# A change to a kernel

A Trainium2 kernel in raw Bass. Each change is traced through the code before it is run; then its result is given, and at the end why.

## The inputs

From the reference program:

~~~python
D_MODEL = 1024
BATCH = 1
SEQ = 256
DEPTH = 2
N_MIXERS = 2
N_HEADS = 16
HEAD_DIM = 64
NSA_KV_GROUPS = 4
NSA_Q_PER_GROUP = N_HEADS // NSA_KV_GROUPS
CMP_BLOCK = 32
CMP_STRIDE = 16
CMP_HIDDEN = 256
SEL_BLOCK = 64
SEL_TOPK = 16
SEL_Q_CHUNK = 64
WINDOW = 512
Q_BLOCK = 128
NUM_BUCKETS = 32
MAX_DISTANCE = 128
D_FF = 2816
RMS_EPS = 1e-6
NEG_INF = -1e30
FORCED_SCORE = 1e9
Q_DIM = N_HEADS * HEAD_DIM
KV_DIM = NSA_KV_GROUPS * HEAD_DIM
NSA_IN_DIM = Q_DIM + 6 * KV_DIM + 3 * N_HEADS
FOX_IN_DIM = 3 * Q_DIM + N_HEADS
N_NSA_LAYERS = (DEPTH + 1) // 2
N_FOX_LAYERS = DEPTH // 2
kernel_name = "nsa_fox_macaron_sandwich_hybrid"
_drawn_inputs = setup_inputs
def setup_inputs(seed: int = 0) -> dict:
    key = jax.random.key(seed)
    ks = jax.random.split(key, 16)
    nrm = lambda k, shape, fan_in: jax.random.normal(k, shape, jnp.float32) * (fan_in ** -0.5)
    dh = HEAD_DIM
    return {
        "x": jax.random.normal(ks[0], (BATCH, SEQ, D_MODEL), jnp.float32),
        "norm_g": 1.0 + 0.05 * jax.random.normal(ks[1], (DEPTH, 6, D_MODEL), jnp.float32),
        "ffn_w_gate": nrm(ks[2], (DEPTH, 2, D_MODEL, D_FF), D_MODEL),
        "ffn_w_up": nrm(ks[3], (DEPTH, 2, D_MODEL, D_FF), D_MODEL),
        "ffn_w_down": nrm(ks[4], (DEPTH, 2, D_FF, D_MODEL), D_FF),
        "rel_bias": 0.5 * jax.random.normal(ks[5], (NUM_BUCKETS, N_HEADS), jnp.float32),
        "nsa_w_in": nrm(ks[6], (N_NSA_LAYERS, D_MODEL, NSA_IN_DIM), D_MODEL),
        "nsa_cmp_pe": 0.1 * jax.random.normal(ks[7], (N_NSA_LAYERS, 2, CMP_BLOCK, dh), jnp.float32),
        "nsa_cmp_w1": nrm(ks[8], (N_NSA_LAYERS, 2, CMP_BLOCK * dh, CMP_HIDDEN), CMP_BLOCK * dh),
        "nsa_cmp_b1": 0.01 * jax.random.normal(ks[9], (N_NSA_LAYERS, 2, CMP_HIDDEN), jnp.float32),
        "nsa_cmp_w2": nrm(ks[10], (N_NSA_LAYERS, 2, CMP_HIDDEN, dh), CMP_HIDDEN),
        "nsa_w_out": nrm(ks[11], (N_NSA_LAYERS, Q_DIM, D_MODEL), Q_DIM),
        "fox_w_in": nrm(ks[12], (N_FOX_LAYERS, D_MODEL, FOX_IN_DIM), D_MODEL),
        "fox_b_f": 2.0 + 0.1 * jax.random.normal(ks[13], (N_FOX_LAYERS, N_HEADS), jnp.float32),
        "fox_w_out": nrm(ks[14], (N_FOX_LAYERS, Q_DIM, D_MODEL), Q_DIM),
    }
def setup_inputs(seed=0):
    import zlib
    import numpy as np
    out = dict(_drawn_inputs(seed))
    spreads = {}
    factors = {'nsa_cmp_b1': 6.62, 'fox_b_f': 30.544}
    for name, (base, spread) in spreads.items():
        noise = np.random.default_rng([zlib.crc32(name.encode()), seed]).standard_normal(out[name].shape)
        drawn = base * np.exp(spread * noise) if base else spread * noise
        out[name] = __import__('jax').numpy.asarray(drawn.astype(out[name].dtype))
    for name, factor in factors.items():
        out[name] = (out[name] * factor).astype(out[name].dtype)
    return out
~~~

## The kernel

This version passes the check below. Parts that the changes do not touch are left out, as marked.

~~~python
from contextlib import ExitStack
import numpy as np
import concourse.bass as bass
from concourse import mybir
F32 = mybir.dt.float32
F32R = mybir.dt.float32r
ALU = mybir.AluOpType
ACT = mybir.ActivationFunctionType
AX = mybir.AxisListType
P = 128
D = 1024
S = 256
KT = D // P
TT = S // P
FF = 2816
UC = 256
NCH = FF // UC
H = 16
DH = 64
G = 4
CB, CS = 32, 16
NC = (S - CB) // CS + 1
CP = 32
HID = 256
NB = 32
NEG = -1e30
EPS = 1e-6
RING = 3
IDLE_START, IDLE_BOUNDARY = 8, 7
LAG = 3
PB = LAG + 1
SCORES = S + P
KINDS = ["ffn", "nsa", "ffn", "ffn", "fox", "ffn"]
UNITS = {"ffn": 3 * NCH, "nsa": 14, "fox": 16}
U0 = [sum(UNITS[k] for k in KINDS[:s]) for s in range(len(KINDS))]
NUNITS = sum(UNITS[k] for k in KINDS)
NSUB = len(KINDS)
FFN_OF = {0: 0, 2: 1, 3: 2, 5: 3}
WHICH = [(0, 0), None, (0, 1), (1, 0), None, (1, 1)]
NORM = [(0, 0), (0, 2), (0, 4), (1, 0), (1, 2), (1, 4)]
C_ID, C_J, C_MASK, C_VALID, C_A1, C_A2, C_R, C_NEG, C_SEL = 0, 128, 256, 512, 514, 530, 546, 548, 564
C_END = 564 + P
GWC = 48 + 2 * H
def t5_bucket(rel):
    n = np.maximum(rel, 0)
    nf = np.maximum(n, 1).astype(np.float32)
    large = 16 + (np.log(nf / np.float32(16)) / np.float32(np.log(8.0)) * np.float32(16)).astype(np.int32)
    return np.where(n < 16, n, np.minimum(large, NB - 1))
# ... lines 49 to 64 left out
    def onehot(rel):
        o = np.zeros((NB + 1, len(rel)), np.float32)
        o[np.where(rel < 0, NB, t5_bucket(rel)), np.arange(len(rel))] = 1.0
        return o
    return c, onehot(S - 1 - np.arange(SCORES))
def trunk(nc, x, norm_g, w_gate, w_up, w_down, rel_bias, nsa_in, cmp_pe, cmp_w1, cmp_b1, cmp_w2,
          nsa_out, fox_in, fox_bf, fox_out, consts, onehots, out, scratch):
    with ExitStack() as ctx:
        def sb(name, shape, dt=F32):
            return ctx.enter_context(nc.sbuf_tensor(name, shape, dt))
        def sem(name):
            return ctx.enter_context(nc.semaphore(name))
        raw = sb("raw", [P, RING, 2048])
        whi = sb("whi", [P, RING, 2048], F32R)
        wlo = sb("wlo", [P, RING, 2048], F32R)
        res = sb("res", [P, TT, D])
        xhi = sb("xhi", [P, KT, S], F32R)
        xlo = sb("xlo", [P, KT, S], F32R)
        hhi = sb("hhi", [P, 2, S], F32R)
        hlo = sb("hlo", [P, 2, S], F32R)
        work = sb("work", [P, 4 * SCORES])
        silu_sb = work[:, 0:512]
        prod_sb = work[:, 512:1024]
        g_pre = sb("g_pre", [P, D])
        g_post = sb("g_post", [P, D])
        normed = sb("normed", [P, TT, D])
        prob = [v.rearrange("p (a n) -> p a n", a=2) for v in
                (work[:, 0:2 * SCORES], work[:, 2 * SCORES:4 * SCORES], normed[:, 0, 0:2 * SCORES], normed[:, 1, 0:2 * SCORES])]
        big = sb("big", [P, 4096])
        skew = big[:, :].rearrange("p (h n) -> p h n", h=H)
        w1 = big[:, :].rearrange("p (k n) -> p k n", k=16)
        kF = big[:, 0:2048].rearrange("p (k n) -> p k n", k=KT)
        vF = big[:, 2048:4096].rearrange("p (t n) -> p t n", t=TT)
        bias = sb("bias", [P, H, S])
        kcv = work[:, 0:1024].rearrange("p (r g t) -> p r g t", r=2, g=2)
        kN = sb("kN", [P, 2, 2, S])
# ... lines 101 to 125 left out
        smallT = sb("smallT", [P, 36])
        vrev = sb("vrev", [H, SCORES])
# ... lines 128 to 150 left out
        ps = ctx.enter_context(nc.psum_tensor("ps", [P, 8, 512], F32))
        ident = cst[:, C_ID:C_ID + P]
        YB, GB, UB, OB, MB = 0, 4, 5, 6, 7
        raw_in = [sem(f"raw_in{i}") for i in range(RING)]
        w_hi, w_lo, unit_done = sem("w_hi"), sem("w_lo"), sem("unit_done")
        res_in = [sem("res0_in"), sem("res1_in")]
        ident_in, first_hi = sem("ident_in"), sem("first_hi")
        second_hi = sem("second_hi")
        cst_in, gw_in, small_in = sem("cst_in"), sem("gw_in"), sem("small_in")
        tab_in, oh_in, w2_in, bf_in = sem("tab_in"), sem("oh_in"), sem("w2_in"), sem("bf_in")
        gpre_in, gpost_in = sem("gpre_in"), sem("gpost_in")
        half_set = sem("half_set")
        sumsq, mean_ready, rstd_ready = sem("sumsq"), sem("mean_ready"), sem("rstd_ready")
        y_ready, yg_ready, res_ready, normed_ready = (
            sem("y_ready"), sem("yg_ready"), sem("res_ready"), sem("normed_ready"))
        res_half, half_sumsq, half_mean = sem("res_half"), sem("half_sumsq"), sem("half_mean")
        xT_ready, xhi_ready, xlo_ready = sem("xT_ready"), sem("xhi_ready"), sem("xlo_ready")
        silu_ready, prod_ready, hhi_ready, hlo_ready = sem("silu_ready"), sem("prod_ready"), sem("hhi_ready"), sem("hlo_ready")
        prodT_mm = sem("prodT_mm")
        ghi_ready, glo_ready = sem("ghi_ready"), sem("glo_ready")
        pre_mm, pre_evac = sem("pre_mm"), sem("pre_evac")
        vrev_out, skew_in = sem("vrev_out"), sem("skew_in")
        bias_mm, bias_ready = sem("bias_mm"), sem("bias_ready")
        proj_ready = sem("proj_ready")
        w1_in = [sem("w1k_in"), sem("w1v_in")]
        pairs_in = [sem("pairsk_in"), sem("pairsv_in")]
        kx_in = sem("kx_in")
        gates_mm, gate_exp, gate_step, gate_ready, gateT_mm = sem("gates_mm"), sem("gate_exp"), sem("gate_step"), sem("gate_ready"), sem("gateT_mm")
        kcmp_zero = sem("kcmp_zero")
        flat_ready, hid_mm, hid_ready, hidR_zero, hidR_ready = sem("flat_ready"), sem("hid_mm"), sem("hid_ready"), sem("hidR_zero"), sem("hidR_ready")
        cmp_mm, cmp_ready = sem("cmp_mm"), sem("cmp_ready")
        sc_mm, sc_step, sc_logits, sc_exp = sem("sc_mm"), sem("sc_step"), sem("sc_logits"), sem("sc_exp")
# ... lines 183 to 193 left out
        STAGES = {"nsa": H, "fox": H // 2}
        def norm_index(s, post, t):
            if s == 0 and not post:
                return t
            if s == NSUB - 1 and post:
                return 4 * s + 2 + t
            return (4 * s + 2 + 2 * t) if post else (4 * s - 1 + 2 * t)
        def G_(u0, c):
            return u0 if isinstance(c, int) and c == 0 else u0 - 1 + 3 * c
        def wait_output(engine, s, t):
            if t == 0:
                engine.wait_ge(y_ready, s + 1)
            else:
                engine.wait_ge(unit_done, U0[s] + UNITS[KINDS[s]])
        block = ctx.enter_context(nc.Block())
        @block.sync
        def _(sp):
            def load(u, uses, view, src):
                if not (isinstance(u, int) and u < RING):
                    sp.wait_ge(w_lo, u - RING + 1)
                dst = raw[:, view[0], :].rearrange("p (a n) -> p a n", a=view[1])
                sp.dma_start(dst, src).then_inc(raw_in[view[0]], 16)
            def load_cols(u, slot, w, c0):
                load(u, None, (slot, KT), w[:, bass.ds(c0, UC)].rearrange("(k p) n -> p k n", p=P))
            def load_rows(u, slot, w, r0):
                load(u, None, (slot, 2), w[bass.ds(r0, UC), :].rearrange("(k p) n -> p k n", p=P))
            def load_small():
                sp.dma_start(cst[:, P:C_END], consts[:, P:C_END]).then_inc(cst_in, 16)
                sp.dma_start(pairs[0:NB + 1, 0:SCORES], onehots).then_inc(oh_in, 16)
                sp.dma_start(tab[0:NB, :], rel_bias).then_inc(tab_in, 16)
                sp.dma_start(tab[NB:NB + 1, :], consts[NB:NB + 1, C_NEG:C_NEG + H]).then_inc(tab_in, 16)
# ... lines 225 to 233 left out
            def load_x(t):
                sp.dma_start(res[:, t, :], x[0, t * P:(t + 1) * P, :]).then_inc(res_in[t], 16)
# ... lines 236 to 283 left out
            def between_sublayers(s):
                for t in range(TT):
                    rstd_of(s, 1, t)
                    if s + 1 < NSUB:
                        rstd_of(s + 1, 0, t)
            def load_gain(s, post):
                i, n = NORM[s]
                dst, signal = (g_post, gpost_in) if post else (g_pre, gpre_in)
                if s > 0:
                    pool.wait_ge(yg_ready if post else normed_ready, TT * s if post else 2 * TT * s)
                pool.dma_start(dst[:, :], bass.AP(norm_g.tensor, (i * 6 + n + post) * D, [[0, P], [1, D]])).then_inc(signal, 16)
            def scale_probs(n):
                b = n % PB
                pool.wait_ge(fac_ready, n + 1)
                for a in range(2):
                    for t, (c0, c1) in enumerate(((0, P), (P, SCORES))):
                        p_ = prob[b][:, a, c0:c1]
                        last = nc.gpsimd.tensor_scalar(p_, p_, fac[:, b, a, t:t + 1], 1.0, ALU.mult, ALU.mult)
                last.then_inc(prob_ready, 1)
# ... lines 303 to 318 left out
            def pair_tokens(kv):
                pool.wait_ge(proj_ready, kv + 3)
                if kv:
                    pool.wait_ge(flat_ready, 1)
                for a in range(2):
                    src = kcv[64 * a:64 * a + 64, kv, :, :]
                    pool.dma_start(pairsv[0:64, a:G:2, :], src).then_inc(pairs_in[kv], 16)
                    pool.dma_start(pairsv[64:128, a:G:2, 0:S - 1], src[:, :, 1:S]).then_inc(pairs_in[kv], 16)
# ... lines 327 to 356 left out
        def _(act):
            def hi(u, slot, uses):
                act.wait_ge(raw_in[slot], 16 * uses)
                if not (isinstance(u, int) and u < RING):
                    act.wait_ge(unit_done, u - RING + 1)
                nc.scalar.activation(whi[:, slot, :], raw[:, slot, :], ACT.Copy).then_inc(w_hi, 1)
            def hi_static(u):
                if u < NUNITS:
                    hi(u, u % RING, u // RING + 1)
            def square(s, post, t):
                i = norm_index(s, post, t)
                if post:
                    src = ps[:, YB + 2 * t:YB + 2 * t + 2, :]
                    wait_output(act, s, t)
                elif s == 0:
                    src = res[:, t, :].rearrange("p (a n) -> p a n", a=2)
                    act.wait_ge(res_in[t], 16)
                if i >= 1:
                    act.wait_ge(sumsq, i)
                if not post and s > 0:
                    j = TT * (s - 1) + t
                    act.wait_ge(res_half, j + 1)
                    nc.scalar.activation(ps[:, OB, :], res[:, t, 0:512], ACT.Square, accum_out=ss_half[:, j:j + 1]).then_inc(half_sumsq, 1)
                    act.wait_ge(res_ready, j + 1)
                    nc.scalar.activation(ps[:, MB, :], res[:, t, 512:1024], ACT.Square, accum_out=ss[:, i:i + 1]).then_inc(sumsq, 1)
                    return
                nc.scalar.activation(ps[:, OB:OB + 2, :], src, ACT.Square, accum_out=ss[:, i:i + 1]).then_inc(sumsq, 1)
            def split_x(s, t):
                for b in range(2):
                    i = 4 * s + 2 * t + b
                    act.wait_ge(xT_ready, i + 1)
                    src = ps[:, GB + 2 * t + b, :].rearrange("p (k n) -> p k n", k=4)
                    nc.scalar.activation(xhi[:, 4 * b:4 * b + 4, t * P:(t + 1) * P], src, ACT.Copy).then_inc(xhi_ready, 1)
            def silu(f, u0, c, first=False):
                act.wait_ge(unit_done, G_(u0, c) + 1)
                if not (isinstance(c, int) and c == 0 and f == 0):
                    act.wait_ge(prod_ready, NCH * f + c)
                nc.scalar.activation(silu_sb, ps[:, GB, :], ACT.Silu).then_inc(silu_ready, 1)
            def hidden_hi(f, c, dst=hhi):
                if isinstance(c, int) and c == 0:
                    act.wait_ge(prodT_mm, f + 1)
                    src = ps[:, MB, :]
                else:
                    act.wait_ge(prod_ready, NCH * f + c + 1)
                    src = prod_sb
                nc.scalar.activation(dst[:, 0:2, :], src.rearrange("p (a n) -> p a n", a=2), ACT.Copy).then_inc(hhi_ready, 1)
            def ffn(s):
                f, u0 = FFN_OF[s], U0[s]
                def chunk(c):
                    r = u0 // RING + c
                    dyn = not isinstance(c, int)
                    def split(k):
                        if dyn or u0 + 3 * c + k < NUNITS:
                            hi(u0 + k + 3 * c, (u0 + k) % RING, (u0 + k) // RING + 1 + c)
                    hidden_hi(f, c - 1)
                    split(1)
                    silu(f, u0, c)
                    split(2)
                    split(3)
                hi_static(u0 + 2)
                silu(f, u0, 0)
                hi_static(u0 + 3)
                chunk(1)
                if s == 0:
                    act.wait_ge(gw_in, 16 * 3)
                    nc.scalar.activation(ghi[:, :, :], gw, ACT.Copy).then_inc(ghi_ready, 1)
                    chunk(2)
                    chunk(3)
                    for k in range(8):
                        act.wait_ge(bias_mm, k + 1)
                        nc.scalar.activation(bias[:, 2 * k:2 * k + 2, :], ps[:, OB + k % 2, :].rearrange("p (a n) -> p a n", a=2),
                                             ACT.Copy).then_inc(bias_ready, 1)
                with act.Fori(4 if s == 0 else 2, NCH - 1) as c:
                    chunk(c)
                hidden_hi(f, NCH - 2)
                hi_static(u0 + 31)
                silu(f, u0, NCH - 1)
                hi_static(u0 + 32)
                hidden_hi(f, NCH - 1, xhi)
                hi_static(u0 + 33)
            def attend(kind, out_unit):
                n0, p0, N = STAGE0[kind], PAIR0[kind], STAGES[kind]
                per = 2 if kind == "nsa" else 1
                def exps(n):
                    b = n % PB
                    act.wait_ge(logits_ready, n + 1)
                    for a in range(2):
                        for t, (c0, c1) in enumerate(((0, P), (P, SCORES))):
                            p_ = prob[b][:, a, c0:c1]
                            last = nc.scalar.activation(p_, p_, ACT.Exp, bias=nmax[:, b, a, t:t + 1], scale=-1.0,
                                                        accum_out=ssum[:, b, a, t:t + 1])
                    last.then_inc(exp_done, 1)
                def heads_hi(k):
                    act.wait_ge(heads_mm, n0 + per * (k + 1))
                    nc.scalar.activation(xhi[:, k, :], ps[:, OB + k % 2, 0:S], ACT.Copy).then_inc(ohi_ready, 1)
                for i in range(N + LAG + 2):
                    if i >= LAG + 2 and (i - LAG - 1) % per == 0:
                        heads_hi((i - LAG - 1) // per - 1)
                    if i < N:
                        exps(n0 + i)
                    if i in (N, N + 2):
                        hi_static(out_unit + (i - N) // 2)
            act.dma_start(ident, consts[:, C_ID:C_ID + P]).then_inc(ident_in, 16)
            square(0, 0, 0)
            act.wait_ge(raw_in[0], 16)
            for cols, signal in ((slice(0, 1024), first_hi), (slice(1024, 2048), w_hi)):
                nc.scalar.activation(whi[:, 0, cols], raw[:, 0, cols], ACT.Copy).then_inc(signal, 1)
            split_x(0, 0)
            square(0, 0, 1)
            hi_static(1)
            split_x(0, 1)
            for s, kind in enumerate(KINDS):
# ... lines 469 to 471 left out
                else:
                    nproj = 10 if kind == "nsa" else 12
                    def evacuate(k):
                        act.wait_ge(unit_done, u0 + k + 1)
                        src = ps[:, GB + k % 2, :].rearrange("p (a n) -> p a n", a=2)
                        scale = 1.0
# ... lines 478 to 484 left out
                        else:
# ... lines 486 to 490 left out
                            return
                        nc.scalar.activation(dst, src, ACT.Copy, scale=scale).then_inc(proj_ready, 1)
                    hi_static(u0 + 2)
                    for k in range(1, nproj):
# ... lines 495 to 508 left out
                        if kind == "fox" and k == 3:
                            act.wait_ge(f_step, 2)
                            nc.scalar.activation(fT[:, 2, :], fT[:, 1, :], ACT.Exp, scale=-1.0).then_inc(f_exp, 1)
                            act.wait_ge(f_exp, 1)
                            nc.scalar.activation(fT[:, 3, :], fT[:, 2, :], ACT.Ln, bias=1.0).then_inc(f_ln, 1)
                    evacuate(nproj - 1)
                    if kind == "nsa":
                        act.wait_ge(sc_logits, 1)
                        nc.scalar.activation(sc[:, :, :, :], sc[:, :, :, :], ACT.Exp).then_inc(sc_exp, 1)
                    attend(kind, u0 + nproj + 2)
# ... lines 519 to 521 left out
                if s + 1 < NSUB:
                    u = U0[s + 1] + 1
                    act.wait_ge(raw_in[u % RING], 16 * (u // RING + 1))
                    act.wait_ge(unit_done, u - RING + 1)
                    nc.scalar.activation(whi[:, u % RING, 0:1024], raw[:, u % RING, 0:1024], ACT.Copy).then_inc(second_hi, 1)
                    square(s + 1, 0, 0)
                    nc.scalar.activation(whi[:, u % RING, 1024:2048], raw[:, u % RING, 1024:2048], ACT.Copy).then_inc(w_hi, 1)
                square(s, 1, 1)
                if s + 1 < NSUB:
# ... lines 531 to 534 left out
        def _(dve):
            def lo(u, slot):
                dve.wait_ge(w_hi, u + 1)
                nc.vector.tensor_tensor(wlo[:, slot, :], raw[:, slot, :], whi[:, slot, :].bitcast(F32), ALU.subtract).then_inc(w_lo, 1)
            def lo_static(u):
                if u < NUNITS:
                    lo(u, u % RING)
            def gain_output(s, t):
                if t == 0:
                    dve.wait_ge(gpost_in, 16 * (s + 1))
                wait_output(dve, s, t)
                dve.wait_ge(sumsq, norm_index(s, 1, t) + 1)
                nc.vector.tensor_tensor(normed[:, t, :].rearrange("p (a n) -> p a n", a=2), ps[:, YB + 2 * t:YB + 2 * t + 2, :],
                                        g_post[:, :].rearrange("p (a n) -> p a n", a=2), ALU.mult).then_inc(yg_ready, 1)
            def add_output(s, t):
                i = norm_index(s, 1, t)
                dve.wait_ge(yg_ready, TT * s + t + 1)
                dve.wait_ge(rstd_ready, i + 1)
                for cols, signal in ((slice(0, 512), res_half), (slice(512, 1024), res_ready)):
                    nc.vector.scalar_tensor_tensor(res[:, t, cols], normed[:, t, cols], rstd[:, i:i + 1], res[:, t, cols],
                                                   ALU.mult, ALU.add).then_inc(signal, 1)
            def norm_input(s, t):
                i = norm_index(s, 0, t)
                if t == 0:
                    dve.wait_ge(gpre_in, 16 * (s + 1))
                dve.wait_ge(res_in[t] if s == 0 else res_ready, 16 if s == 0 else TT * (s - 1) + t + 1)
                dve.wait_ge(rstd_ready, i + 1)
                for cols in (slice(0, 512), slice(512, 1024)):
                    nc.vector.scalar_tensor_tensor(normed[:, t, cols], res[:, t, cols], rstd[:, i:i + 1], g_pre[:, cols],
                                                   ALU.mult, ALU.mult).then_inc(normed_ready, 1)
            def split_x(s, t):
                for b in range(2):
                    dve.wait_ge(xhi_ready, 4 * s + 2 * t + b + 1)
                    src = ps[:, GB + 2 * t + b, :].rearrange("p (k n) -> p k n", k=4)
                    at = (slice(None), slice(4 * b, 4 * b + 4), slice(t * P, (t + 1) * P))
                    nc.vector.tensor_tensor(xlo[at], src, xhi[at].bitcast(F32), ALU.subtract).then_inc(xlo_ready, 1)
            def hidden(f, u0, c, hi_=hhi, lo_=hlo, done=None):
                dve.wait_ge(unit_done, done or u0 + 2 + 3 * c)
                dve.wait_ge(silu_ready, NCH * f + c + 1)
                if not (isinstance(c, int) and c == 0 and f == 0):
                    dve.wait_ge(hlo_ready, NCH * f + c)
                nc.vector.tensor_tensor(prod_sb, silu_sb, ps[:, UB, :], ALU.mult).then_inc(prod_ready, 1)
                dve.wait_ge(hhi_ready, NCH * f + c + 1)
                src = ps[:, MB, :] if isinstance(c, int) and c == 0 else prod_sb
                nc.vector.tensor_tensor(lo_[:, 0:2, :], src.rearrange("p (a n) -> p a n", a=2), hi_[:, 0:2, :].bitcast(F32),
                                        ALU.subtract).then_inc(hlo_ready, 1)
            def ffn(s):
                f, u0 = FFN_OF[s], U0[s]
                def chunk(c):
                    hidden(f, u0, c - 1)
                    for k in (1, 2, 3):
                        if not isinstance(c, int) or u0 + 3 * c + k < NUNITS:
                            lo(u0 + k + 3 * c, (u0 + k) % RING)
                lo_static(u0 + 2)
                lo_static(u0 + 3)
                chunk(1)
                if s == 0:
                    dve.wait_ge(ghi_ready, 1)
                    nc.vector.tensor_tensor(glo[:, :, :], gw, ghi[:, :, :].bitcast(F32), ALU.subtract).then_inc(glo_ready, 1)
                    dve.wait_ge(pre_mm, 1)
                    nc.vector.tensor_copy(smallT[:, :], ps[:, MB, 0:36])
                    nc.vector.tensor_copy(vrev[:, :], ps[0:H, MB, 64:64 + SCORES]).then_inc(pre_evac, 1)
                    chunk(2)
                    chunk(3)
                with dve.Fori(4 if s == 0 else 2, NCH - 1) as c:
                    chunk(c)
                hidden(f, u0, NCH - 2)
                for k in (31, 32):
                    lo_static(u0 + k)
                hidden(f, u0, NCH - 1, xhi, xlo, u0 + 31)
                lo_static(u0 + 33)
            def attend(kind, out_unit, after_logits):
                n0, p0, N = STAGE0[kind], PAIR0[kind], STAGES[kind]
                per = 2 if kind == "nsa" else 1
                mask = cst[:, C_MASK:C_MASK + S]
                def logits(n):
                    b = n % PB
                    dve.wait_ge(scores_mm, n + 1)
                    if n >= PB:
                        dve.wait_ge(probT_mm, n - PB + 1)
                    for a in range(2):
                        for t, (c0, c1) in enumerate(((0, P), (P, SCORES))):
                            j0 = P if t == 0 else 0
                            add = bias[:, n, j0:S] if kind == "nsa" else mask[:, j0:S]
                            last = nc.vector.tensor_tensor_reduce(
                                out=prob[b][:, a, c0:c1], in0=ps[:, 2 * (n % 2) + a, c0:c1], in1=add, scale=-1.0, scalar=3e38,
                                op0=ALU.add, op1=ALU.min, accum_out=nmax[:, b, a, t:t + 1])
                    last.then_inc(logits_ready, 1)
                def factors(n):
                    b = n % PB
                    dve.wait_ge(exp_done, n + 1)
                    if kind == "nsa":
                        nc.vector.reciprocal(rsum[:, b], ssum[:, b]).then_inc(rsum_ready, 1)
                        dve.wait_ge(rsum_ready, n + 1)
                        g_ = gate[:, :, 16 + n:48:16].rearrange("p t a -> p a t")
                        nc.vector.tensor_tensor(fac[:, b], rsum[:, b], g_, ALU.mult).then_inc(fac_ready, 1)
                    else:
                        nc.vector.reciprocal(fac[:, b], ssum[:, b]).then_inc(fac_ready, 1)
                def probs_T(n):
                    b = n % 2
                    dve.wait_ge(probT_mm, n + 1)
                    if n >= 2:
                        dve.wait_ge(heads_mm, n - 1)
                    nc.vector.tensor_copy(probT[:, b], ps[:, GB:GB + 2, 0:SCORES]).then_inc(probT_ready, 1)
                def heads_lo(k):
                    dve.wait_ge(ohi_ready, p0 + k + 1)
                    nc.vector.tensor_tensor(xlo[:, k, :], ps[:, OB + k % 2, 0:S], xhi[:, k, :].bitcast(F32),
                                            ALU.subtract).then_inc(olo_ready, 1)
                for i in range(N + LAG + 2):
                    if i < N:
                        logits(n0 + i)
                    if i in after_logits:
                        after_logits[i]()
                    if i == N:
                        factors(n0 + i - 1)
                        lo_static(out_unit)
                    if i == N + 3:
                        lo_static(out_unit + 1)
                    if LAG <= i < N + LAG:
                        probs_T(n0 + i - LAG)
                    if 1 <= i < N:
                        factors(n0 + i - 1)
                    if i >= LAG + 2 and (i - LAG - 1) % per == 0:
                        heads_lo((i - LAG - 1) // per - 1)
# ... lines 659 to 661 left out
            dve.wait_ge(w_hi, 1)
            nc.vector.tensor_tensor(wlo[:, 0, 1024:2048], raw[:, 0, 1024:2048], whi[:, 0, 1024:2048].bitcast(F32), ALU.subtract).then_inc(w_lo, 1)
            split_x(0, 0)
            norm_input(0, 1)
            lo_static(1)
            split_x(0, 1)
            for s, kind in enumerate(KINDS):
# ... lines 669 to 671 left out
                else:
# ... lines 673 to 751 left out
                        def spread(v):
                            return bass.AP(v[:, :, :].tensor, v[:, :, :].offset, [list(v[:, :, :].ap[0]), [1, TT * H], [0, NC]])
                        nc.vector.tensor_tensor(s3, s3, spread(cmx), ALU.subtract).then_inc(sc_logits, 1)
                    def compressed_probs():
                        dve.wait_ge(sc_exp, 1)
                        nc.vector.tensor_reduce(csum[:, :, :].rearrange("p t h -> p (t h)"), s3, AX.X, ALU.add).then_inc(sc_step, 1)
                        dve.wait_ge(sc_step, 3)
                        nc.vector.reciprocal(cfac[:, :, :], csum[:, :, :]).then_inc(sc_step, 1)
# ... lines 760 to 765 left out
                        dve.wait_ge(probc_zero, 1)
                        nc.vector.tensor_tensor(probc.rearrange("p t h c -> p (t h) c")[:, :, 0:NC], s3, spread(cfac), ALU.mult).then_inc(probc_ready, 1)
                    def compressed_transposed():
                        for t in range(TT):
                            dve.wait_ge(probcT_mm, t + 1)
                            nc.vector.tensor_copy(probcT[:, :, t * P:(t + 1) * P],
                                                  ps[:, MB - t, :].rearrange("p (g n) -> p g n", g=G)).then_inc(probcT_ready, 1)
                    attend(kind, u0 + nproj + 2, {0: compressed_probs, 2: compressed_transposed} if kind == "nsa" else {})
                    for k in range(2, 3):
# ... lines 775 to 778 left out
                if more:
# ... lines 780 to 787 left out
                    nc.vector.tensor_tensor(wlo[:, u % RING, 1024:2048], raw[:, u % RING, 1024:2048], whi[:, u % RING, 1024:2048].bitcast(F32),
                                            ALU.subtract).then_inc(w_lo, 1)
                if more:
                    norm_input(s + 1, 1)
# ... lines 792 to 796 left out
        def _(pe):
            def mm(out_, l, r, start, stop):
                return nc.tensor.matmul(out_, l, r, start=start, stop=stop)
            def split_mm(out_, l, r, start, stop):
                (lh, ll), (rh, rl) = l, r
                mm(out_, lh, rh, start, False)
                mm(out_, lh, rl, False, False)
                return mm(out_, ll, rh, False, stop)
            def wcols(slot):
                return [w[:, slot, :].rearrange("p (k n) -> p k n", k=KT) for w in (whi, wlo)]
            def wrows(slot):
                return [w[:, slot, :].rearrange("p (k n) -> p k n", k=2) for w in (whi, wlo)]
            def features(u, slot, bank, between=None):
                pe.wait_ge(w_lo, u + 1)
                wh, wl = wcols(slot)
                for a in range(2):
                    if a == 1 and between:
                        between()
                    for k in range(KT):
                        last = split_mm(ps[:, bank, a * S:(a + 1) * S], (wh[:, k, a * P:(a + 1) * P], wl[:, k, a * P:(a + 1) * P]),
                                        (xhi[:, k, :], xlo[:, k, :]), k == 0, k == KT - 1)
                last.then_inc(unit_done, 1)
            def tokens(u, slot, bank, tiles=(0, 1), x_parts=None, before={}):
                pe.wait_ge(w_lo, u + 1)
                wh, wl = wcols(slot)
                for t in tiles:
                    for k in range(KT):
                        if k in before:
                            before[k]()
                        if x_parts is not None and k in (0, 4):
                            pe.wait_ge(xlo_ready, x_parts + 1 + k // 4)
                        last = split_mm(ps[:, bank, t * UC:(t + 1) * UC], (xhi[:, k, t * P:(t + 1) * P], xlo[:, k, t * P:(t + 1) * P]),
                                        (wh[:, k, :], wl[:, k, :]), k == 0, k == KT - 1)
                if TT - 1 in tiles:
                    last.then_inc(unit_done, 1)
            def row_products(slot, left, k, t, first=False, final=False):
                wh, wl = wrows(slot)
                l = [v[:, t * P:(t + 1) * P] for v in left(k)]
                for b in range(2):
                    last = split_mm(ps[:, YB + 2 * t + b, :], l, (wh[:, k, 512 * b:512 * b + 512], wl[:, k, 512 * b:512 * b + 512]), first, final)
                return last
            def rows(u, slot, left, first):
                pe.wait_ge(w_lo, u + 1)
                for k in range(2):
                    for t in range(TT):
                        last = row_products(slot, left, k, t, first and k == 0)
                last.then_inc(unit_done, 1)
            def close_sublayer(u, lefts, inputs_ready):
                for t in range(TT):
                    for i in range(2):
                        if t == 0:
                            pe.wait_ge(w_lo, u + i + 1)
                            inputs_ready(i)
                        for k in range(2):
                            last = row_products((u + i) % RING, lefts[i], k, t, False, i == 1 and k == 1)
                        if t == 0:
                            if i == 1:
                                last.then_inc(y_ready, 1)
                        else:
                            last.then_inc(unit_done, 1)
            def transpose_input(s, t, halves=(0, 1)):
                for b in halves:
                    pe.wait_ge(normed_ready, 2 * (TT * s + t) + b + 1)
                    for k in range(4):
                        last = nc.tensor.transpose(ps[:, GB + 2 * t + b, k * P:(k + 1) * P], normed[:, t, (4 * b + k) * P:(4 * b + k + 1) * P], ident)
                    last.then_inc(xT_ready, 1)
            def hold_clock(n):
                for _ in range(n):
                    mm(ps[:, GB, 0:P], ident, ident, True, True)
            def open_sublayer(s):
                u0 = U0[s]
                hold_clock(IDLE_START if s == 0 else IDLE_BOUNDARY)
                transpose_input(s, 0)
                tokens(u0, u0 % RING, GB, (0,), 4 * s)
                tokens(u0 + 1, (u0 + 1) % RING, UB, (0,),
                       before={4: lambda: transpose_input(s, 1, (0,)), 6: lambda: transpose_input(s, 1, (1,))})
                tokens(u0, u0 % RING, GB, (1,), 4 * s + 2)
                tokens(u0 + 1, (u0 + 1) % RING, UB, (1,))
            def setup():
                pe.wait_ge(small_in, 32)
                pe.wait_ge(cst_in, 16)
                nc.tensor.transpose(ps[:, MB, 0:36], small[:, :], cst[0:36, C_ID:C_ID + 36])
                pe.wait_ge(tab_in, 32)
                pe.wait_ge(oh_in, 16)
                mm(ps[0:H, MB, 64:64 + SCORES], tab[:, :], back, True, True).then_inc(pre_mm, 1)
            def ffn(s):
                f, u0 = FFN_OF[s], U0[s]
                def first_T():
                    pe.wait_ge(prod_ready, NCH * f + 1)
                    for a in range(2):
                        for t in range(TT):
                            last = nc.tensor.transpose(ps[:, MB, a * S + t * P:a * S + (t + 1) * P],
                                                       prod_sb[:, t * UC + a * P:t * UC + (a + 1) * P], ident)
                    last.then_inc(prodT_mm, 1)
                def gate_(c, slot, first=False):
                    if not (isinstance(c, int) and c == 0):
                        pe.wait_ge(silu_ready, NCH * f + c)
                    features(G_(u0, c), slot, GB, first_T if first else None)
                def up_(c, slot):
                    if not (isinstance(c, int) and c == 0):
                        pe.wait_ge(prod_ready, NCH * f + c)
                    features(u0 + 1 + 3 * c, slot, UB)
                def down_(c, slot, first=False):
                    pe.wait_ge(hlo_ready, NCH * f + c + 1)
                    rows(u0 + 3 + 3 * c, slot, lambda k: (hhi[:, k, :], hlo[:, k, :]), first)
                def chunk(c, first=False):
                    gate_(c, (u0 + 2) % RING, first)
                    down_(c - 1, u0 % RING, first)
                    up_(c, (u0 + 1) % RING)
                chunk(1, True)
                if s == 0:
                    setup()
                    chunk(2)
                    chunk(3)
                    pe.wait_ge(skew_in, 16)
                    for k in range(8):
                        if k >= 2:
                            pe.wait_ge(bias_ready, k - 1)
                        mm(ps[:, OB + k % 2, :], cst[:, C_J:C_J + P], skew[:, 2 * k:2 * k + 2, :], True, True).then_inc(bias_mm, 1)
                with pe.Fori(4 if s == 0 else 2, NCH - 1) as c:
                    chunk(c)
                gate_(NCH - 1, (u0 + 29) % RING)
                pe.wait_ge(prod_ready, NCH * f + NCH - 1)
                features(u0 + 30, (u0 + 30) % RING, UB)
                close_sublayer(u0 + 31, (lambda k: (hhi[:, k, :], hlo[:, k, :]), lambda k: (xhi[:, k, :], xlo[:, k, :])),
                               lambda i: pe.wait_ge(hlo_ready, NCH * f + NCH - 1 + i))
            def gates(bank, c0, c1):
                pe.wait_ge(glo_ready, 1)
                for k in range(KT):
                    last = split_mm(ps[0:c1 - c0, bank, 0:S], (ghi[:, k, c0:c1], glo[:, k, c0:c1]), (xhi[:, k, :], xlo[:, k, :]),
                                    k == 0, k == KT - 1)
                last.then_inc(gates_mm, 1)
            def compress_hidden(kv):
                pe.wait_ge(flat_ready, kv + 1)
                pe.wait_ge(w1_in[kv], 16)
                if kv:
# ... lines 933 to 954 left out
                def side(h):
                    return slice(64 * (h % 2), 64 * (h % 2) + 64)
                def keys(n, a):
                    if kind == "nsa":
                        h, g = n, n // G
                        k_ = kN if h % 2 == g % 2 else kX
                        return h, k_[side(h), a, g // 2, :]
                    h = 2 * (n - n0) + a
                    return h, kFs[a][:, h // 2, :]
                def values(n, a, t):
                    if kind == "nsa":
                        return vN[:, a, t, (n // G) * DH:(n // G + 1) * DH]
                    h = 2 * (n - n0) + a
                    return vF[:, t, h * DH:(h + 1) * DH]
# ... lines 969 to 1065 left out
                    def compressed_T():
                        pe.wait_ge(probc_ready, 1)
                        pe.wait_ge(cmp_ready, 2)
                        for t in range(TT):
                            for g in range(G):
                                last = nc.tensor.transpose(ps[:, MB - t, g * P:(g + 1) * P],
                                                           probc[:, t, G * g:G * g + G, :].rearrange("p h c -> p (h c)"), ident)
                            last.then_inc(probcT_mm, 1)
# ... lines 1074 to 1076 left out
                def heads_of(k):
                    return lambda j: (xhi[:, 2 * k + j, :], xlo[:, 2 * k + j, :])
                def out_rows(k):
                    pe.wait_ge(olo_ready, PAIR0[kind] + 2 * k + 2)
                    rows(u0 + nproj + k, (u0 + nproj + k) % RING, heads_of(k), k == 0)
# ... lines 1082 to 1084 left out
_INS = ["x", "norm_g", "ffn_w_gate", "ffn_w_up", "ffn_w_down", "rel_bias", "nsa_w_in", "nsa_cmp_pe",
        "nsa_cmp_w1", "nsa_cmp_b1", "nsa_cmp_w2", "nsa_w_out", "fox_w_in", "fox_b_f", "fox_w_out"]
def kernel(**inputs):
# ... lines 1088 to 1092 left out
    for name, a in [(n, inputs[n]) for n in _INS] + [("consts", consts), ("onehots", onehots)]:
        a = np.ascontiguousarray(a)
        arrays[f"in_{name}"] = a
        args.append(nc.dram_tensor(f"in_{name}", a.shape, mybir.dt.from_np(a.dtype), kind="ExternalInput").ap())
    args.append(nc.dram_tensor("out_0", (1, S, D), F32, kind="ExternalOutput").ap())
    args.append(nc.dram_tensor("scratch", (H, SCORES), F32, kind="Internal").ap())
# ... lines 1099 to 1102 left out
~~~

## The check

Each version is built for the chip and then run in the instruction-level simulator with its race detector on. The run must end, and the outputs must be finite and agree with the reference within bounds. A version can fail by a data race, a semaphore race, a deadlock, NaN or inf, wrong values, a read of memory that it has not written, or a refusal by the build. The simulator fills memory that was never written with NaN and refuses most reads of bytes that still belong to an earlier tile.

## Change 1, to the kernel above

~~~diff
--- before.py
+++ after.py
@@ -78,13 +78,14 @@
         whi = sb("whi", [P, RING, 2048], F32R)
         wlo = sb("wlo", [P, RING, 2048], F32R)
         res = sb("res", [P, TT, D])
-        xhi = sb("xhi", [P, KT, S], F32R)
-        xlo = sb("xlo", [P, KT, S], F32R)
+        xhl = sb("xhl", [P, KT, 2, S], F32R)
+        xhi, xlo = xhl[:, :, 0, :], xhl[:, :, 1, :]
         hhi = sb("hhi", [P, 2, S], F32R)
         hlo = sb("hlo", [P, 2, S], F32R)
         work = sb("work", [P, 4 * SCORES])
         silu_sb = work[:, 0:512]
         prod_sb = work[:, 512:1024]
+        up_sb = work[:, 1024:1536]
         g_pre = sb("g_pre", [P, D])
         g_post = sb("g_post", [P, D])
         normed = sb("normed", [P, TT, D])
@@ -167,6 +168,7 @@
         xT_ready, xhi_ready, xlo_ready = sem("xT_ready"), sem("xhi_ready"), sem("xlo_ready")
         silu_ready, prod_ready, hhi_ready, hlo_ready = sem("silu_ready"), sem("prod_ready"), sem("hhi_ready"), sem("hlo_ready")
         prodT_mm = sem("prodT_mm")
+        gate_cross, up_cross, gate_sum, up_sum = sem("gate_cross"), sem("up_cross"), sem("gate_sum"), sem("up_sum")
         ghi_ready, glo_ready = sem("ghi_ready"), sem("glo_ready")
         pre_mm, pre_evac = sem("pre_mm"), sem("pre_evac")
         vrev_out, skew_in = sem("vrev_out"), sem("skew_in")
@@ -387,11 +389,25 @@
                     act.wait_ge(xT_ready, i + 1)
                     src = ps[:, GB + 2 * t + b, :].rearrange("p (k n) -> p k n", k=4)
                     nc.scalar.activation(xhi[:, 4 * b:4 * b + 4, t * P:(t + 1) * P], src, ACT.Copy).then_inc(xhi_ready, 1)
-            def silu(f, u0, c, first=False):
+            def cross_of(bank):
+                return ps[:, bank:bank + 2, S:2 * S]
+            def gate_cross_out(f, u0, c):
                 act.wait_ge(unit_done, G_(u0, c) + 1)
-                if not (isinstance(c, int) and c == 0 and f == 0):
-                    act.wait_ge(prod_ready, NCH * f + c)
-                nc.scalar.activation(silu_sb, ps[:, GB, :], ACT.Silu).then_inc(silu_ready, 1)
+                act.wait_ge(prod_ready, NCH * f + c)
+                nc.scalar.activation(silu_sb.rearrange("p (a n) -> p a n", a=2), cross_of(GB), ACT.Copy).then_inc(gate_cross, 1)
+            def up_cross_out(f, u0, c, done=None):
+                act.wait_ge(unit_done, done or u0 + 2 + 3 * c)
+                nc.scalar.activation(up_sb.rearrange("p (a n) -> p a n", a=2), cross_of(OB), ACT.Copy).then_inc(up_cross, 1)
+            def silu(f, u0, c):
+                if isinstance(c, int) and c == 0:
+                    act.wait_ge(unit_done, u0 + 1)
+                    if f > 0:
+                        act.wait_ge(prod_ready, NCH * f)
+                    src = ps[:, GB, :]
+                else:
+                    act.wait_ge(gate_sum, (NCH - 1) * f + c)
+                    src = silu_sb
+                nc.scalar.activation(silu_sb, src, ACT.Silu).then_inc(silu_ready, 1)
             def hidden_hi(f, c, dst=hhi):
                 if isinstance(c, int) and c == 0:
                     act.wait_ge(prodT_mm, f + 1)
@@ -408,10 +424,16 @@
                     def split(k):
                         if dyn or u0 + 3 * c + k < NUNITS:
                             hi(u0 + k + 3 * c, (u0 + k) % RING, (u0 + k) // RING + 1 + c)
-                    hidden_hi(f, c - 1)
-                    split(1)
+                    if dyn or c > 1:
+                        up_cross_out(f, u0, c - 1)
+                        split(1)
+                        hidden_hi(f, c - 1)
+                    else:
+                        hidden_hi(f, c - 1)
+                        split(1)
+                    gate_cross_out(f, u0, c)
+                    split(2)
                     silu(f, u0, c)
-                    split(2)
                     split(3)
                 hi_static(u0 + 2)
                 silu(f, u0, 0)
@@ -428,10 +450,13 @@
                                              ACT.Copy).then_inc(bias_ready, 1)
                 with act.Fori(4 if s == 0 else 2, NCH - 1) as c:
                     chunk(c)
+                up_cross_out(f, u0, NCH - 2)
+                hi_static(u0 + 31)
                 hidden_hi(f, NCH - 2)
-                hi_static(u0 + 31)
+                gate_cross_out(f, u0, NCH - 1)
+                hi_static(u0 + 32)
                 silu(f, u0, NCH - 1)
-                hi_static(u0 + 32)
+                up_cross_out(f, u0, NCH - 1, u0 + 31)
                 hidden_hi(f, NCH - 1, xhi)
                 hi_static(u0 + 33)
             def attend(kind, out_unit):
@@ -568,12 +593,27 @@
                     src = ps[:, GB + 2 * t + b, :].rearrange("p (k n) -> p k n", k=4)
                     at = (slice(None), slice(4 * b, 4 * b + 4), slice(t * P, (t + 1) * P))
                     nc.vector.tensor_tensor(xlo[at], src, xhi[at].bitcast(F32), ALU.subtract).then_inc(xlo_ready, 1)
-            def hidden(f, u0, c, hi_=hhi, lo_=hlo, done=None):
-                dve.wait_ge(unit_done, done or u0 + 2 + 3 * c)
-                dve.wait_ge(silu_ready, NCH * f + c + 1)
-                if not (isinstance(c, int) and c == 0 and f == 0):
+            def main_of(bank):
+                return ps[:, bank:bank + 2, 0:S]
+            def gate_add(f, c):
+                dve.wait_ge(gate_cross, (NCH - 1) * f + c)
+                v = silu_sb.rearrange("p (a n) -> p a n", a=2)
+                nc.vector.tensor_tensor(v, v, main_of(GB), ALU.add).then_inc(gate_sum, 1)
+            def hidden(f, u0, c, hi_=hhi, lo_=hlo):
+                if isinstance(c, int) and c == 0:
+                    dve.wait_ge(unit_done, u0 + 2)
+                    dve.wait_ge(silu_ready, NCH * f + 1)
+                    if f > 0:
+                        dve.wait_ge(hlo_ready, NCH * f)
+                    nc.vector.tensor_tensor(prod_sb, silu_sb, ps[:, UB, :], ALU.mult).then_inc(prod_ready, 1)
+                else:
+                    dve.wait_ge(up_cross, (NCH - 1) * f + c)
+                    v = up_sb.rearrange("p (a n) -> p a n", a=2)
+                    nc.vector.tensor_tensor(v, v, main_of(OB), ALU.add).then_inc(up_sum, 1)
+                    dve.wait_ge(up_sum, (NCH - 1) * f + c)
+                    dve.wait_ge(silu_ready, NCH * f + c + 1)
                     dve.wait_ge(hlo_ready, NCH * f + c)
-                nc.vector.tensor_tensor(prod_sb, silu_sb, ps[:, UB, :], ALU.mult).then_inc(prod_ready, 1)
+                    nc.vector.tensor_tensor(prod_sb, silu_sb, up_sb, ALU.mult).then_inc(prod_ready, 1)
                 dve.wait_ge(hhi_ready, NCH * f + c + 1)
                 src = ps[:, MB, :] if isinstance(c, int) and c == 0 else prod_sb
                 nc.vector.tensor_tensor(lo_[:, 0:2, :], src.rearrange("p (a n) -> p a n", a=2), hi_[:, 0:2, :].bitcast(F32),
@@ -583,6 +623,8 @@
                 def chunk(c):
                     hidden(f, u0, c - 1)
                     for k in (1, 2, 3):
+                        if k == 2:
+                            gate_add(f, c)
                         if not isinstance(c, int) or u0 + 3 * c + k < NUNITS:
                             lo(u0 + k + 3 * c, (u0 + k) % RING)
                 lo_static(u0 + 2)
@@ -599,9 +641,10 @@
                 with dve.Fori(4 if s == 0 else 2, NCH - 1) as c:
                     chunk(c)
                 hidden(f, u0, NCH - 2)
-                for k in (31, 32):
-                    lo_static(u0 + k)
-                hidden(f, u0, NCH - 1, xhi, xlo, u0 + 31)
+                lo_static(u0 + 31)
+                gate_add(f, NCH - 1)
+                lo_static(u0 + 32)
+                hidden(f, u0, NCH - 1, xhi, xlo)
                 lo_static(u0 + 33)
             def attend(kind, out_unit, after_logits):
                 n0, p0, N = STAGE0[kind], PAIR0[kind], STAGES[kind]
@@ -816,6 +859,17 @@
                         last = split_mm(ps[:, bank, a * S:(a + 1) * S], (wh[:, k, a * P:(a + 1) * P], wl[:, k, a * P:(a + 1) * P]),
                                         (xhi[:, k, :], xlo[:, k, :]), k == 0, k == KT - 1)
                 last.then_inc(unit_done, 1)
+            def twin_features(u, slot, bank, between=None):
+                pe.wait_ge(w_lo, u + 1)
+                wh, wl = wcols(slot)
+                for a in range(2):
+                    if a == 1 and between:
+                        between()
+                    for k in range(KT):
+                        cols = slice(a * P, (a + 1) * P)
+                        mm(ps[:, bank + a, 0:2 * S], wh[:, k, cols], xhl[:, k, :, :].rearrange("p b n -> p (b n)"), k == 0, False)
+                        last = mm(ps[:, bank + a, 0:S], wl[:, k, cols], xhi[:, k, :], False, k == KT - 1)
+                last.then_inc(unit_done, 1)
             def tokens(u, slot, bank, tiles=(0, 1), x_parts=None, before={}):
                 pe.wait_ge(w_lo, u + 1)
                 wh, wl = wcols(slot)
@@ -889,35 +943,44 @@
                                                        prod_sb[:, t * UC + a * P:t * UC + (a + 1) * P], ident)
                     last.then_inc(prodT_mm, 1)
                 def gate_(c, slot, first=False):
-                    if not (isinstance(c, int) and c == 0):
-                        pe.wait_ge(silu_ready, NCH * f + c)
-                    features(G_(u0, c), slot, GB, first_T if first else None)
-                def up_(c, slot):
-                    if not (isinstance(c, int) and c == 0):
-                        pe.wait_ge(prod_ready, NCH * f + c)
-                    features(u0 + 1 + 3 * c, slot, UB)
+                    if first:
+                        pe.wait_ge(silu_ready, NCH * f + 1)
+                    else:
+                        pe.wait_ge(gate_sum, (NCH - 1) * f + c - 1)
+                    twin_features(G_(u0, c), slot, GB, first_T if first else None)
+                def up_(c, slot, first=False, u=None):
+                    if not first:
+                        pe.wait_ge(up_sum, (NCH - 1) * f + c - 1)
+                    twin_features(u or u0 + 1 + 3 * c, slot, OB)
                 def down_(c, slot, first=False):
                     pe.wait_ge(hlo_ready, NCH * f + c + 1)
                     rows(u0 + 3 + 3 * c, slot, lambda k: (hhi[:, k, :], hlo[:, k, :]), first)
                 def chunk(c, first=False):
                     gate_(c, (u0 + 2) % RING, first)
                     down_(c - 1, u0 % RING, first)
-                    up_(c, (u0 + 1) % RING)
+                    up_(c, (u0 + 1) % RING, first)
                 chunk(1, True)
                 if s == 0:
+                    pe.wait_ge(up_sum, 1)
                     setup()
-                    chunk(2)
-                    chunk(3)
+                    gate_(2, (u0 + 2) % RING)
+                    down_(1, u0 % RING)
+                    pe.wait_ge(pre_evac, 1)
+                    up_(2, (u0 + 1) % RING)
+                    gate_(3, (u0 + 2) % RING)
+                    down_(2, u0 % RING)
+                    pe.wait_ge(up_sum, 2)
                     pe.wait_ge(skew_in, 16)
                     for k in range(8):
                         if k >= 2:
                             pe.wait_ge(bias_ready, k - 1)
                         mm(ps[:, OB + k % 2, :], cst[:, C_J:C_J + P], skew[:, 2 * k:2 * k + 2, :], True, True).then_inc(bias_mm, 1)
+                    pe.wait_ge(bias_ready, 8)
+                    up_(3, (u0 + 1) % RING)
                 with pe.Fori(4 if s == 0 else 2, NCH - 1) as c:
                     chunk(c)
                 gate_(NCH - 1, (u0 + 29) % RING)
-                pe.wait_ge(prod_ready, NCH * f + NCH - 1)
-                features(u0 + 30, (u0 + 30) % RING, UB)
+                up_(NCH - 1, (u0 + 30) % RING, False, u0 + 30)
                 close_sublayer(u0 + 31, (lambda k: (hhi[:, k, :], hlo[:, k, :]), lambda k: (xhi[:, k, :], xlo[:, k, :])),
                                lambda i: pe.wait_ge(hlo_ready, NCH * f + NCH - 1 + i))
             def gates(bank, c0, c1):
~~~

### Trace

1. Inventory, in diff order.
 - Buffers: `xhl` [P, 8, 2, 256] replaces `xhi` and `xlo`, which become views. `up_sb` is `work[:, 1024:1536]`.
 - Semaphores: `gate_cross`, `up_cross`, `gate_sum`, `up_sum`.
 - ACT: `gate_cross_out` reads banks 4 and 5, columns 256:512, into `silu_sb`. `up_cross_out` reads banks 6 and 7 into `up_sb`. `silu` reads bank 4 for c=0 and otherwise works in place on `silu_sb`.
 - ACT `chunk` and the FFN tail are reordered.
 - DVE: `gate_add` and a rewritten `hidden`. `gate_add` is placed before `lo` k=2 and in the tail.
 - PE: `twin_features` on banks 4/5 and 6/7. `gate_` and `up_` have new waits.
 - PE: the s == 0 part has new waits around `setup()` and the bias products.

2. Sizes and operands. `xhl` holds 4096 floats per partition, the same as the two tensors it replaces. `work` has 4*384 = 1536 columns, so `up_sb` ends exactly at its edge. The moving operand `xhl[:, k, :, :]` flattens to 512 contiguous elements, and its output is 512 fp32, one 2 KiB bank. The Trainium skill's PSUM page allows exactly that much. The new DVE adds take one SBUF and one PSUM input, within that page's limit of one PSUM tensor input. These operands are legal.

3. Arithmetic. Does the new sum equal the old one? Columns 0:256 collect wh*xhi + wl*xhi, and columns 256:512 collect wh*xlo. The first matmul (k == 0) has start and covers the whole bank. The second, narrower one has start False and accumulates over written bits. Cross plus main gives the old three terms. The last full-width matmul has stop False, and the PSUM page says the last flag has no observable effect. The values agree.

4. Chunk 1 on PE. `gate_(1)` waits `silu_ready` 11f+1, so bank 4 has been read. Its a=1 half goes to bank 5, which still held up unit 0. Between the halves `first_T` waits `prod_ready` 11f+1, which follows the DVE read of bank 5. `first_T` writes bank 7. `down_(0)` waits `hlo_ready` 11f+1, after both readers of bank 7. `up_(1, first=True)` has no wait of its own, but it stands after that down on PE. Bank 7 is covered by the down's wait.

5. Steady counts. NCH is 11, so each FFN makes 10 `gate_cross`, 10 `gate_sum`, 10 `up_cross` and 10 `up_sum` increments.
 - c=2, f=0: `gate_` waits `gate_sum` 1. `up_` waits `up_sum` 1, which comes from `hidden(1)`.
 - c=6: both wait for 5.
 - c=10: both wait for 9.
 - ACT makes `up_cross` 1..8 in chunks 2..9, then 9 and 10 in the tail. For the last one, `done` is u0+31, which matches up unit u0+30.
 The counts agree.

6. Overwrite of `up_sb`. Could ACT write it for c-1 while DVE still multiplies c-2? The preceding ACT chunk ran `gate_cross_out(c-1)`, which waits `prod_ready` 11f+c-1, the product of chunk c-2. That wait covers it.

7. The s == 0 part. PE now runs `chunk(1, True)`, then `pe.wait_ge(up_sum, 1)`, then `setup()`. The question is who raises `up_sum` to 1, and what that engine waits on. The only increment printed is in DVE `hidden` with c not 0: `nc.vector.tensor_tensor(v, v, main_of(OB), ALU.add).then_inc(up_sum, 1)`. DVE `chunk(c)` calls `hidden(f, u0, c - 1)`:
 - `chunk(1)` calls `hidden(0)`, the c == 0 branch, which increments only `prod_ready` and later `hlo_ready`.
 - `chunk(2)` calls `hidden(1)`, the first to increment `up_sum`.

8. What stands between DVE `chunk(1)` and `chunk(2)` at s == 0? These lines are outside every hunk: `dve.wait_ge(ghi_ready, 1)`, the `glo` subtraction, `dve.wait_ge(pre_mm, 1)`, two copies out of bank 7 ending in `pre_evac`, then `chunk(2)`. The line offsets on each side, +40 and then +42 after two added lines, confirm that nothing moved there.

9. Who raises `pre_mm`? Its one increment is in PE `setup()`: `mm(ps[0:H, MB, 64:64 + SCORES], ...).then_inc(pre_mm, 1)`. `setup()` follows the new `pe.wait_ge(up_sum, 1)` in PE's program. So PE holds at `up_sum` 0 for an increment in DVE `chunk(2)`, and DVE holds at `pre_mm` 0 for an increment in PE `setup()`.

10. Can either side get past by another path? `silu_ready`, `prod_ready` and `gate_cross` do not feed `up_sum`. DVE is one in-order stream, so `hidden(1)` cannot overtake the `pre_mm` wait. ACT may get through `ghi_ready` and then `up_cross_out(1)`, since unit 4 is finished, raising `up_cross` to 1. It then stops in `hidden_hi(0, 1)` on `prod_ready` 2, which is also inside DVE `chunk(2)`. No other printed line increments `up_sum` or `pre_mm`. The cycle is closed.

11. Can DVE even reach that point? `chunk(1)` needs `gate_cross` 1, which ACT gives after unit_done 3 and `prod_ready` 1. Unit 2, gate 1, needs only `silu_ready` 1 and `prod_ready` 1. `lo` k=1..3 cover units 3, 4 and 5. Units 3 and 4 feed PE's `down_(0)` and `up_(1)`, so PE completes chunk 1 and arrives at the wait. Both engines reach their halts.

12. The rest, briefly. Before the bias products, PE waits `up_sum` 2. DVE's `hidden(2)` sits in its `chunk(3)`, with no bias wait before it, so that wait is sound in isolation. `pe.wait_ge(bias_ready, 8)` protects banks 6 and 7 before `up_(3)`. Omitted lines such as those of `tables` could touch other buffers, but they cannot reorder the printed DVE or PE streams.

13. Weighing. Nothing met in the start or chunk 1 looks unordered or illegal. The PE/DVE cycle over `up_sum` and `pre_mm` occurs on every schedule in the first FFN. The forecast is a deadlock.

Verdict before the run: it deadlocks (chance of passing: 3 in 100).

### Result

The version deadlocked.

~~~text
DeadlockException: Deadlock detected!
simulate(): machine quiescent with 9 timeline(s) still parked — deadlock:
  Core 0: DVE waits for PE, PE waits for DVE.
  The program has branches, so an instruction said to be still to come may never run.
  Core 0: DVE is stuck at I-1579 (TensorCopy, kernel.py:637): pre_mm (Sem145) is 0 and must be >= 1. PE I-2780 (Matmult, kernel.py:842) would add 1, but comes 3 instructions after I-2776, where PE is stuck.
  Core 0: PE is stuck at I-2776 (EventSemaphore, just before kernel.py:932): up_sum (Sem142) is 0 and must be >= 1. DVE I-1582 (TensorTensor, kernel.py:612) would add 1, but comes 2 instructions after I-1579, where DVE is stuck; 13 more instructions would add to it.
  Core 0: ACT is stuck at I-689 (Activation, kernel.py:418): prod_ready (Sem135) is 1 and must be >= 2. DVE I-1586 (TensorTensor, kernel.py:616) would add 1, but comes 4 instructions after I-1579, where DVE is stuck; 16 more instructions would add to it.
  Core 0: SP is stuck at I-98 (DMACopy, kernel.py:217): w_lo (Sem104) is 7 and must be >= 8. DVE I-1590 (TensorTensor, kernel.py:563) would add 1, but comes 6 instructions after I-1579, where DVE is stuck; 76 more instructions would add to it.
  Core 0: PL is stuck at I-333 (DMACopy, kernel.py:311): pre_evac (Sem146) is 0 and must be >= 1. DVE I-1580 (TensorCopy, kernel.py:638) would add 1
~~~

## Trying a fix

Step 9 found this cycle: DVE's I-1579 needs `pre_mm` (Sem145) at 1 from PE I-2780, behind I-2776; PE's `up_sum` (Sem142) needs DVE I-1582. DVE's `chunk(2)` must precede the `pre_mm` wait; PE's wait must stay, since `setup()` overwrites bank 7.

~~~diff
--- before.py
+++ after.py
@@ -634,8 +634,8 @@
                     dve.wait_ge(ghi_ready, 1)
                     nc.vector.tensor_tensor(glo[:, :, :], gw, ghi[:, :, :].bitcast(F32), ALU.subtract).then_inc(glo_ready, 1)
+                    chunk(2)
                     dve.wait_ge(pre_mm, 1)
                     nc.vector.tensor_copy(smallT[:, :], ps[:, MB, 0:36])
                     nc.vector.tensor_copy(vrev[:, :], ps[0:H, MB, 64:64 + SCORES]).then_inc(pre_evac, 1)
-                    chunk(2)
                     chunk(3)
                 with dve.Fori(4 if s == 0 else 2, NCH - 1) as c:
~~~

`hidden(1)` now raises `up_sum` before DVE waits for `setup()`. The rest of DVE `chunk(2)` needs at most `unit_done` 7, for unit 9's split; PE reaches it through `gate_(2)` and `down_(1)`, before its `pre_evac` wait. `up_(2)` still waits for both copies out of bank 7. The later `pre_evac` could meet a left-out wait, and later FFNs or attention may hide another fault; both look unlikely. Chance of passing: 86 in 100.

The patched version passed the check.

The pass confirms that the moved `chunk(2)` breaks the cycle and that the waits around `pre_evac` hold; the patched version was not run on a chip. "DVE's `chunk(2)` must precede the `pre_mm` wait" is too strong: only the `up_sum` add in `hidden(f, u0, 1)` has to. The patch cures the fault but puts the bank 7 copies, and so `pre_evac`, behind `gate_add(f, 2)` and the splits of units 7 to 9.

## Why change 1 failed

The deciding rule is that each engine runs its own program in order, so a wait blocks every increment that comes later in that program.

Before the change, `up_` used bank 5 and nothing preceded `setup()` that needed `hidden(1)`, so the same DVE wait could be met.

A chip would hang as well: the Trainium skill's page on debugging hangs lists unsatisfiable waits as a cause.

The trace in hindsight. The forecast of a deadlock was right, and by the real cause. Steps 7 to 9 decided it, pairing the new `up_sum` wait with the unmoved `pre_mm` wait.

Step 11 is false in one detail: "`lo` k=1..3 cover units 3, 4 and 5". With c=1 and u0=0, `lo(u0 + k + 3 * c, ...)` covers units 4, 5 and 6. Unit 3 comes from `lo_static(u0 + 3)`. Units 0 to 6 make 7 increments, as the message's `w_lo` of 7 shows. Steps 4 and 11 also pass over the `w_lo` wait that opens `twin_features`: unit 2 needs `w_lo` 3 and `up_(1)` needs `w_lo` 5, and both counts come. The conclusion that PE reaches its wait still holds.

Step 10's prediction that ACT stops at `prod_ready` 2 is confirmed. The later protections in step 12 were not reached in the failing run; the patched version ran through them and passed. The deciding steps did not rest on left-out lines.

To carry over. When a change adds a wait, find the increments that the wait counts. Then check that no engine that makes one of them waits, earlier in its program, for work that comes after the new wait, directly or through other engines.
